# A change to a kernel

A Trainium2 kernel in Tile. Each change is traced through the code before it is run; then its result is given, and at the end why.

## The inputs

From the reference program:

~~~python
D_MODEL = 1024
BATCH = 1
SEQ = 512
DEPTH = 2
DEC_BATCH = 8
DEC_SEQ = 8
PAST_LEN = 4096
PAGE_SIZE = 128
D_INNER = 2 * D_MODEL
SSD_HEAD_DIM = 64
SSD_HEADS = D_INNER // SSD_HEAD_DIM
SSD_GROUPS = 8
SSD_HPG = SSD_HEADS // SSD_GROUPS
D_STATE = 128
CONV_W = 4
CONV_DIM = D_INNER + 2 * SSD_GROUPS * D_STATE
SSD_IN_DIM = D_INNER + CONV_DIM + SSD_HEADS
CHUNK = 128
POOL_WINDOWS = (2, 4, 8, 16)
N_POOL_GROUPS = len(POOL_WINDOWS)
D_POOL = D_MODEL
POOL_GROUP_DIM = D_POOL // N_POOL_GROUPS
MAX_WIN = max(POOL_WINDOWS)
D_FF = 2816
N_SSD_LAYERS = (DEPTH + 1) // 2
N_POOL_LAYERS = DEPTH // 2
EPS = 1e-6
kernel_name = 'ssd_pool_macaron_decode'
_drawn_inputs = setup_inputs
def setup_inputs(seed: int = 0) -> dict:
    key = jax.random.key(seed)
    ks = jax.random.split(key, 24)
    f32 = jnp.float32
    def nrm(k, shape, scale):
        return jax.random.normal(k, shape, f32) * scale
    dt0 = jnp.exp(jax.random.uniform(ks[13], (N_SSD_LAYERS, SSD_HEADS), f32, math.log(1e-3), math.log(0.1)))
    return {
        'x_prompt': nrm(ks[0], (BATCH, SEQ, D_MODEL), 1.0),
        'x_sample': nrm(ks[1], (DEC_BATCH, DEC_SEQ, D_MODEL), 1.0),
        'state_ssm': nrm(ks[2], (N_SSD_LAYERS, DEC_BATCH, SSD_HEADS, SSD_HEAD_DIM, D_STATE), 0.1),
        'state_conv': nrm(ks[3], (N_SSD_LAYERS, DEC_BATCH, CONV_W - 1, CONV_DIM), 1.0),
        'state_pool': nrm(ks[4], (N_POOL_LAYERS, DEC_BATCH, MAX_WIN - 1, D_POOL), 1.0),
        'ffn_norm': 1.0 + nrm(ks[5], (DEPTH, 2, D_MODEL), 0.02),
        'ffn_w_gate': nrm(ks[6], (DEPTH, 2, D_MODEL, D_FF), D_MODEL ** -0.5),
        'ffn_w_up': nrm(ks[7], (DEPTH, 2, D_MODEL, D_FF), D_MODEL ** -0.5),
        'ffn_w_down': nrm(ks[8], (DEPTH, 2, D_FF, D_MODEL), D_FF ** -0.5),
        'mix_norm': 1.0 + nrm(ks[9], (DEPTH, D_MODEL), 0.02),
        'ssd_w_in': nrm(ks[10], (N_SSD_LAYERS, D_MODEL, SSD_IN_DIM), D_MODEL ** -0.5),
        'ssd_conv_w': nrm(ks[11], (N_SSD_LAYERS, CONV_W, CONV_DIM), CONV_W ** -0.5),
        'ssd_conv_b': nrm(ks[12], (N_SSD_LAYERS, CONV_DIM), 0.02),
        'ssd_dt_bias': dt0 + jnp.log(-jnp.expm1(-dt0)),
        'ssd_a_log': jnp.log(jax.random.uniform(ks[14], (N_SSD_LAYERS, SSD_HEADS), f32, 1.0, 16.0)),
        'ssd_d': 1.0 + nrm(ks[15], (N_SSD_LAYERS, SSD_HEADS), 0.1),
        'ssd_norm': 1.0 + nrm(ks[16], (N_SSD_LAYERS, D_INNER), 0.02),
        'ssd_w_out': nrm(ks[17], (N_SSD_LAYERS, D_INNER, D_MODEL), D_INNER ** -0.5),
        'pool_w_in': nrm(ks[18], (N_POOL_LAYERS, D_MODEL, D_POOL), D_MODEL ** -0.5),
        'pool_w_group': nrm(ks[19], (N_POOL_LAYERS, N_POOL_GROUPS, POOL_GROUP_DIM, POOL_GROUP_DIM), POOL_GROUP_DIM ** -0.5),
        'pool_scale': 1.0 + nrm(ks[20], (N_POOL_LAYERS, D_POOL), 0.1),
        'pool_w_out': nrm(ks[21], (N_POOL_LAYERS, D_POOL, D_MODEL), D_POOL ** -0.5),
        'final_norm': 1.0 + nrm(ks[22], (D_MODEL,), 0.02),
    }
def setup_inputs(seed=0):
    import zlib
    import numpy as np
    out = dict(_drawn_inputs(seed))
    spreads = {}
    factors = {'ffn_norm': 3.669, 'ssd_norm': 11.97, 'final_norm': 7.942, 'pool_scale': 5.481}
    for name, (base, spread) in spreads.items():
        noise = np.random.default_rng([zlib.crc32(name.encode()), seed]).standard_normal(out[name].shape)
        drawn = base * np.exp(spread * noise) if base else spread * noise
        out[name] = __import__('jax').numpy.asarray(drawn.astype(out[name].dtype))
    for name, factor in factors.items():
        out[name] = (out[name] * factor).astype(out[name].dtype)
    return out
~~~

## The kernel

This version passes the check below. Parts that the changes do not touch are left out, as marked.

~~~python
from contextlib import ExitStack
import concourse.bass as bass
import concourse.tile as tile
from concourse import mybir
from concourse.masks import make_identity
from concourse._compat import with_exitstack
F32 = mybir.dt.float32
F32R = mybir.dt.float32r
AF = mybir.ActivationFunctionType
ALU = mybir.AluOpType
AX = mybir.AxisListType
PSUM = bass.MemoryType.PSUM
DRAM = bass.MemoryType.DRAM
P = 128
D = 1024
KD = D // P
SEQ = 512
NB = 8
NS = 8
T = SEQ + NB * NS
# ... lines 21 to 27 stand in the diff
CONV_DIM = 4096
HEADS = 32
DT0 = D_INNER + CONV_DIM
XW = 612
XS0 = SEQ + 3
XST = NS + 3
WINDOWS = (2, 4, 8, 16)
UB = 15
US0 = SEQ + UB
UST = NS + UB
UW = US0 + NB * UST + 1
# ... lines 39 to 41 left out
def trunk(ctx, tc, x_prompt, x_sample, state_ssm, state_conv, state_pool,
# ... lines 43 to 47 left out
    V, S, G, PE = nc.vector, nc.scalar, nc.gpsimd, nc.tensor
    const = ctx.enter_context(tc.tile_pool(name="const", bufs=1))
    res = ctx.enter_context(tc.tile_pool(name="res", bufs=1))
    raw = ctx.enter_context(tc.tile_pool(name="raw", bufs=2))
    spl = ctx.enter_context(tc.tile_pool(name="spl", bufs=6))
    sm = ctx.enter_context(tc.tile_pool(name="sm", bufs=2))
    dram = ctx.enter_context(tc.tile_pool(name="dram", bufs=1, space=DRAM))
    psum = {}
    def banks(n):
# ... lines 57 to 59 left out
        psum["acc"] = st.enter_context(tc.tile_pool(name="pa", bufs=n, space=PSUM, reuse_waits="tile"))
        psum["misc"] = st.enter_context(tc.tile_pool(name="pm", bufs=8 - 2 * n, space=PSUM, reuse_waits="tile"))
# ... lines 62 to 73 left out
    sqacc = res.tile([P, T], F32, name="sqacc")
# ... lines 75 to 78 left out
    xin = xs.enter_context(tc.tile_pool(name="xin", bufs=1, side="right", reuse_waits="tile"))
# ... lines 80 to 95 left out
    for hf in (0, 1):
        cs = slice(hf * 512, hf * 512 + 512)
        nc.sync.dma_start(out=xn[:, 0:4, cs], in_=x_prompt[0, :, cs].rearrange("(c p) d -> p c d", p=P))
        nc.sync.dma_start(out=xn[0:64, 4, cs], in_=x_sample.rearrange("b s d -> (b s) d")[:, cs])
    def first():
        for o, src, m in ((cols, rows, n), (cw, rows2, P)):
# ... lines 102 to 125 stand in the diff
            PE.matmul(out=pt[0:n, c:c + 1], lhsT=acc[:, t0:t0 + n], rhs=ones[:, 0:1], start=True, stop=True)
        m = sm.tile([P, 5], F32, name="rm")
        V.memset(m, 1.0)
        V.tensor_scalar(out=m[:, 0:4], in0=pt[:, 0:4], scalar1=1.0 / width, scalar2=EPS, op0=ALU.mult, op1=ALU.add)
        V.tensor_scalar(out=m[0:64, 4:5], in0=pt[0:64, 4:5], scalar1=1.0 / width, scalar2=EPS, op0=ALU.mult, op1=ALU.add)
        r = sm.tile([P, 5], F32, name="rr")
        V.reciprocal(out=r, in_=m)
        S.activation(out=r, in_=r, func=AF.Sqrt)
        t = sm.tile([P, 5], F32, name="rt")
        V.tensor_tensor(out=t, in0=r, in1=r, op=ALU.mult)
        V.tensor_tensor(out=t, in0=t, in1=m, op=ALU.mult)
        V.tensor_scalar(out=t, in0=t, scalar1=-0.5, scalar2=1.5, op0=ALU.mult, op1=ALU.add)
        V.tensor_tensor(out=r, in0=r, in1=t, op=ALU.mult)
        return r
    def rbcast(r):
        pt, pt2 = misc(), misc()
        for c, (t0, n) in enumerate(BLOCKS):
            o = pt[:, t0:t0 + n] if c < 4 else pt2[:, 0:n]
            PE.matmul(out=o, lhsT=r[0:n, c:c + 1].broadcast_to([n, P]), rhs=ident[0:n, 0:n], start=True, stop=True)
        return pt, pt2[:, 0:T - SEQ]
    def rnorm():
        r0, r1 = rbcast(rnat(sqacc, D))
        S.copy(out=rb[:, 0:SEQ], in_=r0)
        S.copy(out=rb[:, SEQ:T], in_=r1)
# ... lines 150 to 156 stand in the diff
        return hhi, hlo
    def wnorm(pool, fp, gname, g0):
        hh = {}
        for k, j in ((0, 0), (0, 1), (1, 0), (1, 1), (2, 0), (2, 1), (3, 0), (3, 1)):
            hh[k, j] = pool.tile([P, 7, HALF], F32R, name=f"wh{k}{j}")
        def fused(o, xs, g, sub):
            V.scalar_tensor_tensor(out=o, in0=xs, scalar=g, in1=sub, op0=ALU.mult, op1=ALU.subtract)
        def direct(slot, d0, h):
            for k in range(4):
                xs, g = halves(x[:, d0 + k])[:, h], col(gname, g0 + d0 + k)
                S.activation(out=hh[k, 0][:, slot], in_=xs, func=AF.Identity, scale=g)
                fused(hh[k, 1][:, slot], xs, g, hh[k, 0][:, slot].bitcast(F32))
# ... lines 169 to 177 left out
        for k in range(4):
            q = [fo[:, k, 0, 0], fo[:, k, 0, 1], fo[:, k, 1, 0], fo[:, k, 1, 1]] if k < 2 else [ee[2 * k - 4 + a][:, b] for a in range(2) for b in range(2)]
            t.append(dict(zip((3, 4, 5, 6), q)))
            x1, x2 = halves(x[:, k]), halves(x[:, 4 + k])
            g1, g2 = col(gname, g0 + k), col(gname, g0 + 4 + k)
            (G if k < 3 else V).tensor_tensor(out=t[k][3], in0=x1[:, 1], in1=x1[:, 0], op=ALU.subtract)
            S.activation(out=t[k][3], in_=t[k][3], func=AF.Identity, scale=g1)
            fused(t[k][4], x2[:, 1], g2, t[k][3])
            fused(t[k][6], x2[:, 0], g2, t[k][4])
            fused(t[k][5], x1[:, 0], g1, t[k][4])
            mixed(6, k)
        for slot in (4, 3, 5):
# ... lines 190 to 196 stand in the diff
        k = src.shape[1]
        hi, lo = w[:, 0, 0:k], w[:, 1, 0:k]
        if src.ndim == 4:
            hi, lo = [a.rearrange("p k (c f) -> p k c f", c=src.shape[2]) for a in (hi, lo)]
        S.copy(out=hi, in_=src)
        (eng or V).tensor_tensor(out=lo, in0=src, in1=hi.bitcast(F32), op=ALU.subtract)
        return w
    def load(src, shape):
        rw = raw.tile([P, 2048], F32, name="raw")
        n = shape[0] * shape[1]
        v = rw[:, 0:n].rearrange("p (k f) -> p k f", f=shape[1])
        nc.sync.dma_start(out=v, in_=src)
        return v
    def unit(src, eng=None):
        kn = src.shape[1]
        v = load(src, src.shape[1:])
        bl = [block(v[:, k:min(k + 4, kn)], eng) for k in range(0, kn, 4)]
        return [(bl[k // 4][:, 0, k % 4], bl[k // 4][:, 1, k % 4]) for k in range(kn)]
    def mm(pt, w, ahi, alo, ks, k0=0):
        n, kn = 0, len(ks)
        for k in ks:
            for lt, a in ((w[k][0], ahi), (w[k][0], alo), (w[k][1], ahi)):
                for h in range(2):
                    PE.matmul(out=pt[:, h, 0:HALF], lhsT=lt, rhs=a[:, k0 + k, h * HALF:(h + 1) * HALF],
                              start=n == 0, stop=n == 3 * kn - 1)
                n += 1
    def prep(wp, mats, n):
# ... lines 224 to 230 stand in the diff
            G.tensor_tensor(out=s[3], in0=blk[1], in1=s[1], op=ALU.subtract)
            st.append([blk[0], blk[1], blk[3], s[1], s[0], s[2], s[3]])
        w = {}
        for i in range(n):
# ... lines 235 to 241 stand in the diff
            pt = acc_tile()
            for m in range(2):
                wb = w[i, m] if (i, m) in w else block(st[m][i])
                n = 0
                for k in range(4):
                    for j, h in ((0, 0), (0, 1), (1, 0)):
                        PE.matmul(out=pt[:, m, 0:HALF], lhsT=wb[:, j, k], rhs=hh[k, h][:, slot], start=n == 0, stop=n == 11)
                        n += 1
            return pt[:, :, 0:HALF]
        def add(o, a, b, e=V):
            e.tensor_tensor(out=o, in0=a, in1=b, op=ALU.add)
        def scale(e, o, h):
            e.tensor_tensor(out=o, in0=o, in1=rb2[:, h:h + 1].broadcast_to(list(o.shape)), op=ALU.mult)
# ... lines 255 to 265 stand in the diff
        for m in range(2):
            eng.tensor_tensor(out=out[:, m, 1], in0=out[:, m, 1], in1=rb2, op=ALU.mult)
        done(1)
        c12 = out[:, :, 0, 1]
        add(c12, prod(6, 2), t5)
        scale(V, c12, 1)
        done(0)
    def kview(w):
        return w.rearrange("(k p) f -> p k f", p=P)
    def split(hi, lo, src, eng=None):
        S.copy(out=hi, in_=src)
        (eng or V).tensor_tensor(out=lo, in0=src, in1=hi.bitcast(F32), op=ALU.subtract)
    def add_x(d, pt, scale, last):
        if scale == 1.0:
            V.tensor_tensor(out=halves(x[:, d]), in0=pt[:, :, 0:HALF], in1=halves(x[:, d]), op=ALU.add)
        else:
            V.scalar_tensor_tensor(out=halves(x[:, d]), in0=pt[:, :, 0:HALF], scalar=scale, in1=halves(x[:, d]), op0=ALU.mult, op1=ALU.add)
        if last:
# ... lines 284 to 297 stand in the diff
                for g, ks in enumerate(order):
                    w = wb[g][h]
                    for k in ks:
                        ghi, glo = acts[k]
                        for lt, a in ((w[:, 0, k - min(ks)], ghi), (w[:, 0, k - min(ks)], glo), (w[:, 1, k - min(ks)], ghi)):
# ... lines 303 to 311 stand in the diff
        def start(p, n):
            return prep(fp, [load(w[:, :, p * 256:(p + 1) * 256], (8, 256)) for w in (wg, wu)], n)
        pre = start(0, 3)
        tail()
        with ExitStack() as hs:
# ... lines 317 to 322 stand in the diff
                o = fp.tile([P, 2, 2, 2, HALF], F32, name="fo")
                def gate(j):
                    aj, bj = o[:, 0, j].rearrange("p h t -> p (h t)"), o[:, 1, j].rearrange("p h t -> p (h t)")
                    S.activation(out=aj, in_=aj, func=AF.Silu)
# ... lines 327 to 340 stand in the diff
        gp = dst.enter_context(tc.tile_pool(name="ffg", bufs=3, reuse_waits="tile"))
        dp = dst.enter_context(tc.tile_pool(name="ffd", bufs=3, reuse_waits="tile"))
        fp = fst.enter_context(tc.tile_pool(name="ffn", bufs=1, reuse_waits="tile"))
        return dst, fst, (gp, dp, fp)
    def ssd(tail):
        win = kview(ssd_w_in[0])
        wout = kview(ssd_w_out[0])
        ystack = ExitStack()
        yp = ystack.enter_context(tc.tile_pool(name="sy", bufs=1, side="right", reuse_waits="tile"))
        with ExitStack() as st:
            hp = st.enter_context(tc.tile_pool(name="h", bufs=1, side="right", reuse_waits="tile"))
            rw = load(win[:, :, DT0:DT0 + HEADS], (8, HEADS))
            wdt = [block(rw[:, k:k + 4].unsqueeze(2).broadcast_to([P, 4, 4, HEADS])) for k in (0, 4)]
            wconv = {ct: unit(win[:, :, D_INNER + ct * P:D_INNER + ct * P + P], G) for ct in (16, 24)}
            tail()
            hhi, hlo = norm(hp, "mix", 0)
            sc = st.enter_context(tc.tile_pool(name="sc", bufs=1, reuse_waits="tile"))
# ... lines 358 to 368 left out
            G.memset(bmask, 1.0)
            for k in range(3):
                bm = bmask[32 * k:32 * (k + 1)]
                G.affine_select(out=bm, in_=bm, pattern=[[-NS, 4]], compare_op=ALU.is_ge, fill=0.0, base=0, channel_multiplier=1)
                G.affine_select(out=bm, in_=bm, pattern=[[NS, 4]], compare_op=ALU.is_ge, fill=0.0, base=NS - 1, channel_multiplier=-1)
            dp = st.enter_context(tc.tile_pool(name="dt", bufs=1, reuse_waits="tile"))
            gp = st.enter_context(tc.tile_pool(name="sg", bufs=1, reuse_waits="tile"))
# ... lines 376 to 382 stand in the diff
                ext = wk.tile([P, XW], F32, name="ext")
                es = ext[:, XS0:XS0 + NB * XST].rearrange("p (b e) -> p b e", e=XST)
                G.memset(ext[:, 0:3], 0.0)
                G.tensor_copy(out=es[:, :, 0:3], in_=cst[:, ct].rearrange("p (b e) -> p b e", e=3))
                V.tensor_tensor(out=ext[:, 3:3 + HALF], in0=pt[:, 0, 0:HALF], in1=rb[:, 0:HALF], op=ALU.mult)
                V.tensor_tensor(out=ext[:, 3 + HALF:XS0], in0=pt[:, 1, 0:TAIL], in1=rb[:, HALF:SEQ], op=ALU.mult)
                V.tensor_tensor(out=es[:, :, 3:XST], in0=pt[:, 1, TAIL:HALF].rearrange("p (b e) -> p b e", e=NS),
                                in1=rb[:, SEQ:T].rearrange("p (b e) -> p b e", e=NS), op=ALU.mult)
                G.tensor_copy(out=tails[:, ct, 0:3], in_=ext[:, SEQ:SEQ + 3])
                G.tensor_copy(out=tails[:, ct, 3:27].rearrange("p (b e) -> p b e", e=3), in_=es[:, :, XST - 3:XST])
                a = wk.tile([P, XW], F32, name="cacc")
                n = XS0 + NB * XST - 3
                S.activation(out=a[:, 0:n], in_=ext[:, 0:n], func=AF.Identity, scale=cw[:, ct:ct + 1], bias=col("cb", ct))
                for k in range(1, 4):
# ... lines 397 to 407 stand in the diff
                nc.sync.dma_start(out=cf, in_=state_conv[0].rearrange("b t c -> (b t) c")[:, q * 1024:(q + 1) * 1024])
                pt = misc()
                for i in range(8):
# ... lines 411 to 417 stand in the diff
            pt = misc()
            PE.transpose(out=pt[:, 0:3], in_=vrow.rearrange("i c h -> i (c h)"), identity=ident[0:3, 0:3])
            hv = dp.tile([P, 3], F32, name="hv")
            V.tensor_copy(out=hv, in_=pt[:, 0:3])
            aneg = dp.tile([P, 1], F32, name="aneg")
            S.activation(out=aneg, in_=hv[:, 1:2], func=AF.Exp)
            V.tensor_scalar(out=aneg, in0=aneg, scalar1=-1.0, scalar2=None, op0=ALU.mult)
            idh = dp.tile([64, HEADS], F32, name="idh")
            V.tensor_reduce(out=idh, in_=ident[0:64, 0:64].rearrange("h (q j) -> h j q", q=2), axis=AX.X, op=ALU.add)
            sel = dp.tile([64, 2, 64], F32, name="sel")
            s2 = dp.tile([64, 2], F32, name="s2")
            mh = dp.tile([64, 16], F32, name="mh")
            V.tensor_reduce(out=s2, in_=idh.rearrange("h (a b) -> h b a", b=2), axis=AX.X, op=ALU.add)
            V.tensor_reduce(out=mh, in_=idh.rearrange("h (a b) -> h a b", b=2), axis=AX.X, op=ALU.add)
            V.tensor_copy(out=sel, in_=bc(s2, 64))
# ... lines 433 to 441 stand in the diff
                for t0, n, o in ((c * P, P, 0), (SEQ + 32 * c, 32, P)):
                    if t0 >= T:
                        continue
                    while n:
                        h = t0 // HALF
                        k = min(n, (h + 1) * HALF - t0)
                        V.tensor_tensor(out=v[ps, o:o + k], in0=pd[ps, h, t0 - h * HALF:t0 - h * HALF + k], in1=rb[ps, t0:t0 + k], op=ALU.mult)
                        t0, n, o = t0 + k, n - k, o + k
            pre = {}
            for ct in (16, 24):
                pre[ct] = conv_in(ct)
# ... lines 453 to 455 left out
            V.tensor_scalar(out=u, in0=e, scalar1=2.0, scalar2=None, op0=ALU.add)
# ... lines 457 to 459 left out
            V.tensor_scalar(out=q, in0=e, scalar1=1.0 / 17, scalar2=1.0 / 15, op0=ALU.mult, op1=ALU.add)
            for k in (13, 11, 9, 7, 5, 3, 1):
                V.tensor_tensor(out=q, in0=q, in1=e, op=ALU.mult)
                V.tensor_scalar(out=q, in0=q, scalar1=1.0 / k, scalar2=None, op0=ALU.add)
            V.scalar_tensor_tensor(out=q, in0=q, scalar=2.0, in1=u, op0=ALU.mult, op1=ALU.mult)
            V.scalar_tensor_tensor(out=q, in0=v, scalar=0.0, in1=q, op0=ALU.max, op1=ALU.add)
            V.tensor_scalar(out=v, in0=q, scalar1=aneg, scalar2=None, op0=ALU.mult)
# ... lines 467 to 473 stand in the diff
                    nc.scalar.dma_start(out=dst[:, c * P:(c + 1) * P], in_=src[32 * c:32 * c + 32, 0:P])
# ... lines 475 to 481 stand in the diff
            S.activation(out=wd, in_=wd, func=AF.Exp)
            V.tensor_tensor(out=wd, in0=wd, in1=q, op=ALU.mult)
            S.activation(out=e, in_=ac, func=AF.Exp)
# ... lines 485 to 487 left out
            for r in range(2):
                ps = slice(32 * r, 32 * r + 32)
                V.tensor_tensor(out=rhs[ps, :, 4 * r:4 * r + 4], in0=e[ps, P + NS - 1:LW:NS].unsqueeze(1).broadcast_to([32, 16, 4]), in1=bc(mh[ps], 4), op=ALU.mult)
# ... lines 491 to 513 left out
            def stack(pt, src):
                s3 = wk.tile([P, 2, 3, 32], F32, name="s3", bufs=1)
                G.tensor_copy(out=s3, in_=src[:, SEQ:T].rearrange("p (q s) -> p q s", q=2).unsqueeze(2).broadcast_to([P, 2, 3, 32]))
                for q in range(2):
                    PE.transpose(out=pt[0:96, q * P:(q + 1) * P], in_=s3[:, q].rearrange("p a s -> p (a s)"), identity=ident)
# ... lines 519 to 525 stand in the diff
                for q in range(2):
                    pt = misc()
                    for i in range(4):
                        PE.transpose(out=pt[:, i * P:(i + 1) * P], in_=nat[:, 4 * q + i], identity=ident)
                    S.copy(out=h0t[:, 4 * q:4 * q + 4], in_=pt.rearrange("p (b n) -> p b n", n=P))
                m = wk.tile([P, 2, T], F32, name="m", bufs=1)
                nc.sync.dma_start(out=m, in_=ad[h0:h0 + 2].unsqueeze(0).broadcast_to([P, 2, T]))
                eb = wk.tile([P, T - P], F32, name="eb", bufs=1)
                for h2 in range(2):
                    nc.sync.dma_start(out=eb[64 * h2:64 * h2 + 64], in_=ed[h0 + h2:h0 + h2 + 1, P:T].broadcast_to([64, T - P]))
                mp = m[:, :, 0:SEQ].rearrange("p h (c l) -> p h c l", l=P)
# ... lines 537 to 593 left out
                fin = wk.tile([P, P], F32, name="fin")
                S.copy(out=fin, in_=pt[:, 0:P])
                nc.sync.dma_start(out=ssm_p[0, 0, h0:h0 + 2].rearrange("h p n -> (h p) n"), in_=fin)
                for q in range(2):
                    pt = misc()
                    PE.matmul(out=pt, lhsT=xw3[:, q].rearrange("s h p -> s (h p)"), rhs=bblk[:, q].rearrange("s b n -> s (b n)"), start=True, stop=True)
                    for i in range(4):
                        b = 4 * q + i
                        V.scalar_tensor_tensor(out=nat[:, b], in0=nat[:, b], scalar=decp[:, pr, b:b + 1], in1=pt[:, i * P:(i + 1) * P], op0=ALU.mult, op1=ALU.add)
                nc.sync.dma_start(out=ssm_s[0, :, h0:h0 + 2].rearrange("b h p n -> (h p) b n"), in_=nat)
            def conv_state(q):
                ncv = dp.tile([27, 2, 512], F32, name="crow")
                for a in range(2):
                    pt = misc()
                    for i in range(4):
                        PE.transpose(out=pt[0:27, i * P:(i + 1) * P], in_=tails[:, 8 * q + 4 * a + i], identity=ident)
                    S.copy(out=ncv[:, a], in_=pt[0:27])
                cs = slice(q * 1024, (q + 1) * 1024)
# ... lines 612 to 634 stand in the diff
                bblk = gp.tile([96, 2, 4, P], F32R, name="bblk")
                cbs = gp.tile([P, T], F32, name="cbs")
                pt = misc()
                for c in range(4):
                    PE.transpose(out=pt[:, c * P:(c + 1) * P], in_=bt[:, c * P:(c + 1) * P], identity=ident)
                S.copy(out=bnat, in_=pt.rearrange("s (c n) -> s c n", n=P))
                pt = misc()
                stack(pt, bt)
                S.copy(out=bns, in_=pt[0:96, 0:2 * P].rearrange("s (q n) -> s q n", q=2))
                S.copy(out=bsp.bitcast(F32R), in_=bns)
                V.tensor_tensor(out=bsp[32:64].bitcast(F32R), in0=bns[32:64], in1=bsp[32:64], op=ALU.subtract)
                for q in range(2):
                    G.tensor_tensor(out=bblk[:, q], in0=bsp[:, q:q + 1].broadcast_to([96, 4, P]), in1=bc(bmask, P), op=ALU.mult)
                pt = misc()
                for c in range(4):
                    PE.matmul(out=pt[:, c * P:(c + 1) * P], lhsT=bt[:, c * P:(c + 1) * P], rhs=ctl[:, c * P:(c + 1) * P], start=True, stop=True)
                S.copy(out=cbs[:, 0:SEQ], in_=pt)
# ... lines 652 to 687 stand in the diff
        win, wout = kview(pool_w_in[0]), kview(pool_w_out[0])
        mstack = ExitStack()
        mp = mstack.enter_context(tc.tile_pool(name="pm", bufs=1, side="right", reuse_waits="tile"))
        with ExitStack() as st:
            hp = st.enter_context(tc.tile_pool(name="h", bufs=1, side="right", reuse_waits="tile"))
            tail()
            pp = st.enter_context(tc.tile_pool(name="pl", bufs=1, reuse_waits="tile"))
            wk = st.enter_context(tc.tile_pool(name="plw", bufs=2, reuse_waits="tile"))
            hhi, hlo = norm(hp, "mix", KD)
            prow = pp.tile([NB * UB, D], F32, name="prow")
# ... lines 698 to 712 left out
            def group(gk, xhi, xlo):
                wgv = kview(pool_w_group[0, gk])
                for j in range(2):
                    f = 2 * gk + j
                    pt = acc_tile()
                    mm(pt, unit(wgv[:, :, j * P:(j + 1) * P]), xhi, xlo, range(2))
                    S.activation(out=halves(mhi[:, f % 4]), in_=pt[:, :, 0:HALF], func=AF.Identity, scale=col("ps", f))
                    V.scalar_tensor_tensor(out=halves(mlo[:, f % 4]), in0=pt[:, :, 0:HALF], scalar=col("ps", f), in1=halves(mhi[:, f % 4].bitcast(F32)),
                                           op0=ALU.mult, op1=ALU.subtract)
            prev = []
            for gk in (3, 2, 1, 0):
# ... lines 724 to 749 left out
                        s = wk.tile([P, UW], F32, name="ws")
# ... lines 751 to 761 left out
                if gk in (2, 1):
                    if gk == 2:
                        mhi = mp.tile([P, 4, T], F32R, name="mhi")
                        mlo = mp.tile([P, 4, T], F32R, name="mlo")
                    group(*prev.pop(0))
            for d in range(KD):
                pd = acc_tile()
                mm(pd, unit(wout[:, 4:8, d * P:(d + 1) * P]), mhi, mlo, (2, 3, 0, 1))
                add_x(d, pd, 1.0, False)
            mhi = mp.tile([P, 4, T], F32R, name="mhi")
            mlo = mp.tile([P, 4, T], F32R, name="mlo")
            for a in prev:
                group(*a)
# ... lines 775 to 781 stand in the diff
    ost = ExitStack()
    def output():
        op = ost.enter_context(tc.tile_pool(name="out", bufs=1, side="right", reuse_waits="tile"))
        wk = ost.enter_context(tc.tile_pool(name="outw", bufs=2, side="right", reuse_waits="tile"))
        yn.append(op.tile([P, 5, D], F32, name="yn"))
        def put(d):
            xg = wk.tile([P, T], F32, name="xg")
            V.tensor_scalar(out=xg, in0=x[:, d], scalar1=col("fin", d), scalar2=None, op0=ALU.mult)
            pt, pt2 = misc(), misc()
            for c, (t0, n) in enumerate(BLOCKS):
                o = pt[0:n, c * P:(c + 1) * P] if c < 4 else pt2[0:n, 0:P]
                PE.transpose(out=o, in_=xg[:, t0:t0 + n], identity=ident)
# ... lines 794 to 800 stand in the diff
                    if c % 2:
                        S.activation(out=y, in_=y, func=AF.Identity, scale=r[0:n, c:c + 1])
                    else:
                        V.tensor_scalar(out=y, in0=y, scalar1=r[0:n, c:c + 1], scalar2=None, op0=ALU.mult)
                    dst = y_prompt[0, t0:t0 + n] if c < 4 else y_sample.rearrange("b s d -> (b s) d")
                    nc.sync.dma_start(out=dst, in_=y)
        return put
    dst, fst, pools = ffn_pools()
    fin = ffn(0, 0, pools, first)
    fst.close()
    def end():
        fin()
        dst.close()
        banks(2)
# ... lines 815 to 822 stand in the diff
    dst, fst, pools = ffn_pools()
    ffn(1, 1, pools, lambda: fin2(pools[1]), output)()
    ost.close()
    fst.close()
    dst.close()
# ... lines 828 to 834 left out
def kernel(**inputs):
# ... lines 836 to 839 left out
    arrays, args = {}, []
    for name in _INS:
        a = np.ascontiguousarray(inputs[name])
        arrays[f"in_{name}"] = a
        args.append(nc.dram_tensor(f"in_{name}", a.shape, mybir.dt.from_np(a.dtype), kind="ExternalInput").ap())
    for i, shape in enumerate(_OUTS):
        args.append(nc.dram_tensor(f"out_{i}", shape, F32, kind="ExternalOutput").ap())
# ... lines 847 to 850 left out
~~~

## The check

Each version is built for the chip and then run in the instruction-level simulator with its race detector on. The run must end, and the outputs must be finite and agree with the reference within bounds. A version can fail by a data race, a semaphore race, a deadlock, NaN or inf, wrong values, a read of memory that it has not written, or a refusal by the build. The simulator fills memory that was never written with NaN and refuses most reads of bytes that still belong to an earlier tile. Tile gives a tile its slot at its first write; tiles of one tag take their slots in the order in which the code first writes them, while other ready work may be reordered; a deadlock over slots is found when the kernel is built.

## Change 1, to the kernel above

~~~diff
--- before.py
+++ after.py
@@ -21,7 +21,6 @@
 HALF = T // 2
 TAIL = SEQ - HALF
 EPS = 1e-6
-DORD = (0, 4, 1, 5, 2, 6, 3, 7)
 BLOCKS = [(c * P, P) for c in range(4)] + [(SEQ, NB * NS)]
 D_FF = 2816
 D_INNER = 2048
@@ -102,24 +101,26 @@
             pt = misc()
             PE.transpose(out=pt[:, 0:m], in_=src[0:m], identity=ident[0:m, 0:m])
             V.tensor_copy(out=o, in_=pt[:, 0:m])
-        for d in DORD:
+        for d in range(KD):
             pt = acc_tile()
             pf = pt.rearrange("p b t -> p (b t)")
             for c, (t0, w) in enumerate(BLOCKS):
                 PE.transpose(out=pf[:, t0:t0 + w], in_=xn[0:w, c, d * P:(d + 1) * P], identity=ident[0:w, 0:w])
-            V.tensor_copy(out=x[:, d], in_=pf[:, 0:T])
-            sumsq(d)
+            if d % 2:
+                S.copy(out=x[:, d], in_=pf[:, 0:T])
+            else:
+                V.tensor_copy(out=x[:, d], in_=pf[:, 0:T])
         xs.close()
     def col(name, i):
         j = vec[name] + i
         return cols[:, j:j + 1]
-    def sumsq(d):
+    def sumsq(d, eng=None):
         if d == 0:
             S.activation(out=sqacc, in_=x[:, 0], func=AF.Square)
         else:
-            sq = sm.tile([P, T], F32, name="sq", bufs=1)
+            sq = sm.tile([P, T], F32, name="sq", bufs=2)
             S.activation(out=sq, in_=x[:, d], func=AF.Square)
-            (V if d == DORD[-1] else G).tensor_tensor(out=sqacc, in0=sqacc, in1=sq, op=ALU.add)
+            (eng or (V if d == KD - 1 else G)).tensor_tensor(out=sqacc, in0=sqacc, in1=sq, op=ALU.add)
     def rnat(acc, width):
         pt = misc()
         for c, (t0, n) in enumerate(BLOCKS):
@@ -150,7 +151,7 @@
     def norm(pool, gname, g0):
         hhi = pool.tile([P, KD, T], F32R, name="hhi")
         hlo = pool.tile([P, KD, T], F32R, name="hlo")
-        for d in DORD:
+        for d in range(KD):
             S.activation(out=hhi[:, d], in_=x[:, d], func=AF.Identity, scale=col(gname, g0 + d))
             V.scalar_tensor_tensor(out=hlo[:, d], in0=x[:, d], scalar=col(gname, g0 + d), in1=hhi[:, d].bitcast(F32), op0=ALU.mult, op1=ALU.subtract)
         rnorm()
@@ -190,7 +191,6 @@
             for k in range(4):
                 mixed(slot, k)
         direct(2, 4, 1)
-        rnorm()
         return hh
     def block(src, eng=None, pool=None):
         w = (pool or spl).tile([P, 2, 4, P], F32R, name="wb")
@@ -224,7 +224,7 @@
         st = []
         for v in mats:
             blk = [v[:, 0:4, 0:P], v[:, 4:8, 0:P], v[:, 0:4, P:2 * P], v[:, 4:8, P:2 * P]]
-            s = [wp.tile([P, 4, P], F32, name="ws", bufs=6) for _ in range(4)]
+            s = [wp.tile([P, 4, P], F32, name="ws", bufs=4) for _ in range(4)]
             G.tensor_tensor(out=s[0], in0=blk[2], in1=blk[3], op=ALU.add)
             G.tensor_tensor(out=s[1], in0=s[0], in1=blk[0], op=ALU.subtract)
             G.tensor_tensor(out=s[2], in0=blk[2], in1=blk[0], op=ALU.subtract)
@@ -235,7 +235,7 @@
             for m, src in enumerate(st):
                 w[i, m] = block(src[i])
         return st, w
-    def wino(wp, pre, out, hh, done, eng):
+    def wino(wp, pre, out, hh, done, eng, late):
         st, w = pre
         e1, e4, u2, t5 = [wp.tile([P, 2, HALF], F32, name=n) for n in ("e1", "e4", "u2", "t5")]
         def prod(i, slot):
@@ -255,11 +255,15 @@
         S.copy(out=e1, in_=prod(0, 0))
         c11 = out[:, :, 0, 0]
         add(c11, prod(1, 1), e1)
-        scale(V, c11, 0)
         S.copy(out=e4, in_=prod(2, 6))
         add(u2, prod(3, 4), e1)
+        if not late:
+            scale(V, c11, 0)
         add(e4, e4, u2, G)
         add(t5, prod(4, 3), u2)
+        if late:
+            late()
+            scale(V, c11, 0)
         p7 = prod(5, 5)
         add(out[:, :, 1, 0], p7, e4)
         add(out[:, :, 1, 1], p7, t5)
@@ -284,14 +288,13 @@
             sumsq(d)
     def down(dp, wv, k0, kn, acts, order, scale, last, out=None, lo_eng=None):
         order = [order[n:n + 4] for n in range(0, kn, 4)]
-        for d in range(0, KD // 2):
+        for d in range(0, KD, 2):
             wb = []
             for ks in order:
-                rw = dp.tile([P, 4, 2, P], F32, name="rd", bufs=2)
+                rw = dp.tile([P, 4, 2 * P], F32, name="rd", bufs=2)
                 a, n = min(ks), len(ks)
-                for h in range(2):
-                    nc.sync.dma_start(out=rw[:, 0:n, h], in_=wv[:, k0 + a:k0 + a + n, (d + 4 * h) * P:(d + 4 * h + 1) * P])
-                wb.append([block(rw[:, 0:n, h], lo_eng, dp) for h in range(2)])
+                nc.sync.dma_start(out=rw[:, 0:n], in_=wv[:, k0 + a:k0 + a + n, d * P:(d + 2) * P])
+                wb.append([block(rw[:, 0:n, h * P:(h + 1) * P], lo_eng, dp) for h in range(2)])
             for h in range(2):
                 pd = acc_tile()
                 n = 0
@@ -303,9 +306,9 @@
                             for q in range(2):
                                 PE.matmul(out=pd[:, q, 0:HALF], lhsT=lt, rhs=a[:, q * HALF:(q + 1) * HALF], start=n == 0, stop=n == 3 * kn - 1)
                             n += 1
-                add_x(d + 4 * h, pd, scale, last)
+                add_x(d + h, pd, scale, last)
                 if out:
-                    out(d + 4 * h)
+                    out(d + h)
     def ffn(i, s, pools, tail, out=None):
         gp, dp, fp = pools
         wg, wu, wd = kview(ffn_w_gate[i, s]), kview(ffn_w_up[i, s]), kview(ffn_w_down[i, s])
@@ -317,6 +320,8 @@
             hp = hs.enter_context(tc.tile_pool(name="h", bufs=1, side="right", reuse_waits="tile"))
             hh = wnorm(hp, fp, "ffn", (2 * i + s) * KD)
             g = {}
+            for d in range(KD):
+                sumsq(d, G if d % 2 else V)
             for p in range(11):
                 ghi = gp.tile([P, 2, T], F32R, name="ghi")
                 glo = gp.tile([P, 2, T], F32R, name="glo")
@@ -327,14 +332,14 @@
                     V.tensor_tensor(out=bj, in0=bj, in1=aj, op=ALU.mult)
                     split(ghi[:, j], glo[:, j], bj)
                     g[2 * p + j] = ghi[:, j], glo[:, j]
-                wino(fp, pre or start(p, 0), o, hh, gate, V if p == 10 else G)
+                wino(fp, pre or start(p, 0), o, hh, gate, V if p == 10 else G, None if p else rnorm)
                 pre = None
                 if p % 2 == 0 and 0 < p < 10:
                     k0 = 2 * p - 4
                     down(dp, wd, k0, 4, [g[k0 + k] for k in range(4)], (0, 1, 2, 3), 0.5, False, lo_eng=G)
-        def finish():
+        def finish(last=True):
             o = out() if out else None
-            down(dp, wd, 16, 6, [g[k] for k in range(16, 22)], (0, 1, 2, 3, 5, 4), 0.5, True, o)
+            down(dp, wd, 16, 6, [g[k] for k in range(16, 22)], (0, 1, 2, 3, 5, 4), 0.5, last, o)
         return finish
     def ffn_pools():
         dst, fst = ExitStack(), ExitStack()
@@ -376,7 +381,7 @@
             wk = st.enter_context(tc.tile_pool(name="swk", bufs=2, reuse_waits="tile"))
             def proj(c0, w=None):
                 pt = acc_tile()
-                mm(pt, w or unit(win[:, :, c0:c0 + P], G), hhi, hlo, DORD)
+                mm(pt, w or unit(win[:, :, c0:c0 + P], G), hhi, hlo, range(KD))
                 return pt
             def conv_in(ct):
                 pt = proj(D_INNER + ct * P, wconv.pop(ct, None))
@@ -397,11 +402,6 @@
                     V.scalar_tensor_tensor(out=a[:, 0:n], in0=ext[:, k:k + n], scalar=cw[:, k * 32 + ct:k * 32 + ct + 1], in1=a[:, 0:n],
                                            op0=ALU.mult, op1=ALU.add)
                 return a
-            def conv(ct, dst):
-                a = pre.pop(ct, None) or conv_in(ct)
-                S.activation(out=dst[:, 0:SEQ], in_=a[:, 0:SEQ], func=AF.Silu)
-                S.activation(out=dst[:, SEQ:T].rearrange("p (b e) -> p b e", e=NS),
-                             in_=a[:, XS0:XS0 + NB * XST].rearrange("p (b e) -> p b e", e=XST)[:, :, 0:NS], func=AF.Silu)
             for q in range(4):
                 crow = dp.tile([27, 2, 512], F32, name="crow")
                 cf = crow[0:24].rearrange("t a b -> t (a b)")
@@ -411,7 +411,7 @@
                     PE.transpose(out=pt[:, i * 24:(i + 1) * 24], in_=cf[:, i * P:(i + 1) * P], identity=ident[0:24, 0:24])
                 S.copy(out=cst[:, q * 8:(q + 1) * 8], in_=pt[:, 0:192].rearrange("p (i t) -> p i t", t=24))
             pd = acc_tile()
-            mm(pd, [(wdt[k // 4][:, 0, k % 4], wdt[k // 4][:, 1, k % 4]) for k in range(8)], hhi, hlo, DORD)
+            mm(pd, [(wdt[k // 4][:, 0, k % 4], wdt[k // 4][:, 1, k % 4]) for k in range(8)], hhi, hlo, range(KD))
             vrow = dp.tile([3, 4, HEADS], F32, name="vrow")
             for i, src in enumerate((ssd_dt_bias, ssd_a_log, ssd_d)):
                 nc.scalar.dma_start(out=vrow[i:i + 1], in_=src.unsqueeze(1).broadcast_to([1, 4, HEADS]))
@@ -433,9 +433,8 @@
             rhs = dp.tile([64, 16, NB], F32, name="rhs")
             G.memset(rhs, 0.0)
             LW = P + 32
-            def t128(name):
-                return dp.tile([P, LW], F32, name=name)
-            v, e, u, q = t128("v"), t128("e"), t128("u"), t128("q")
+            tt = wk.tile([P, NB, P], F32, name="nat").rearrange("p b n -> p (b n)")
+            v, e, u, q, ac, wd = [tt[:, i * LW:(i + 1) * LW] for i in range(6)]
             V.memset(v[64:P, P:LW], 0.0)
             for c in range(4):
                 ps = slice(32 * c, 32 * c + 32)
@@ -467,7 +466,6 @@
             G.memset(e, 1.0)
             G.memset(e[:, 0:1], 0.0)
             G.memset(e[:, P:LW:NS], 0.0)
-            ac = t128("ac")
             V.tensor_tensor_scan(out=ac, data0=e, data1=v, initial=0.0, op0=ALU.mult, op1=ALU.add)
             def spill(dst, src):
                 for c in range(4):
@@ -475,7 +473,6 @@
                 for c in range(2):
                     nc.scalar.dma_start(out=dst[:, SEQ + 32 * c:SEQ + 32 * c + 32], in_=src[32 * c:32 * c + 32, P:LW])
             spill(ad, ac)
-            wd = t128("wd")
             V.tensor_scalar(out=wd[:, 0:P], in0=ac[:, 0:P], scalar1=ac[:, P - 1:P], scalar2=-1.0, op0=ALU.subtract, op1=ALU.mult)
             acs = ac[:, P:LW].rearrange("h (c l) -> h c l", l=NS)
             V.tensor_tensor(out=wd[:, P:LW].rearrange("h (c l) -> h c l", l=NS), in0=acs[:, :, NS - 1:NS].broadcast_to(list(acs.shape)), in1=acs, op=ALU.subtract)
@@ -519,7 +516,7 @@
             def pair(g, j, bt, ctl, bnat, bblk, cbs, xst, zs, yt):
                 h0 = 4 * g + 2 * j
                 pr = 2 * g + j
-                nat = wk.tile([P, NB, P], F32, name="nat", bufs=1)
+                nat = wk.tile([P, NB, P], F32, name="nat")
                 sv = state_ssm[0, :, h0:h0 + 2].rearrange("b h p n -> (h p) b n")
                 nc.sync.dma_start(out=nat, in_=sv)
                 h0t = wk.tile([P, NB, P], F32, name="h0t", bufs=1)
@@ -612,23 +609,17 @@
                 nf = ncv.rearrange("t a b -> t (a b)")
                 nc.sync.dma_start(out=conv_p[0, 0, :, cs], in_=nf[0:3])
                 nc.sync.dma_start(out=conv_s[0].rearrange("b t c -> (b t) c")[:, cs], in_=nf[3:27])
-            def outproj(k0, kn, ynhi, ynlo):
-                for d in range(KD):
+            def outproj(k0, kn, ds):
+                for d in ds:
                     pd = acc_tile()
-                    mm(pd, unit(wout[:, k0:k0 + kn, d * P:(d + 1) * P], G), ynhi, ynlo, range(kn), k0 % 4)
-                    add_x(d, pd, 1.0, k0 + kn == 16)
-            prev = None
-            for g in range(8):
-                if g % 2 == 0:
-                    ynh = yp.tile([P, 4, T], F32R, name="ynhi")
-                    ynl = yp.tile([P, 4, T], F32R, name="ynlo")
-                bt = gp.tile([P, T], F32, name="bt")
-                ctl = gp.tile([P, T], F32, name="ctl")
-                conv(16 + g, bt)
-                conv(24 + g, ctl)
-                if g == 7:
-                    conv_state(2)
-                    conv_state(3)
+                    mm(pd, unit(wout[:, k0:k0 + kn, d * P:(d + 1) * P], G), ynh, ynl, range(kn), k0 % 4)
+                    add_x(d, pd, 1.0, False)
+            def silu(ct, dst):
+                a = pre.pop(ct)
+                S.activation(out=dst[:, 0:SEQ], in_=a[:, 0:SEQ], func=AF.Silu)
+                S.activation(out=dst[:, SEQ:T].rearrange("p (b e) -> p b e", e=NS),
+                             in_=a[:, XS0:XS0 + NB * XST].rearrange("p (b e) -> p b e", e=XST)[:, :, 0:NS], func=AF.Silu)
+            def group(bt, ctl):
                 bnat = gp.tile([P, 4, P], F32, name="bnat")
                 bns = gp.tile([96, 2, P], F32, name="bns")
                 bsp = gp.tile([96, 2, P], F32, name="bsp")
@@ -652,36 +643,68 @@
                 pt = misc()
                 PE.matmul(out=pt[0:64, 0:64], lhsT=bt[:, SEQ:T], rhs=ctl[:, SEQ:T], start=True, stop=True)
                 S.copy(out=cbs[0:64, SEQ:T], in_=pt[0:64, 0:64])
-                ys = []
+                return bnat, bblk, cbs
+            def gsum(ys):
+                gacc = wk.tile([P, T], F32, name="gacc", bufs=1)
+                S.activation(out=gacc, in_=ys[0], func=AF.Square)
+                sq = sm.tile([P, T], F32, name="sq", bufs=2)
+                S.activation(out=sq, in_=ys[1], func=AF.Square)
+                G.tensor_tensor(out=gacc, in0=gacc, in1=sq, op=ALU.add)
+                return rnat(gacc, 256)
+            def gnorm(g, ys, r):
+                rg = rbcast(r)
+                for j in range(2):
+                    for cs, r_ in zip((slice(0, SEQ), slice(SEQ, T)), rg):
+                        V.scalar_tensor_tensor(out=ys[j][:, cs], in0=ys[j][:, cs], scalar=col("sn", 2 * g + j), in1=r_, op0=ALU.mult, op1=ALU.mult)
+                    split(ynh[:, 2 * (g % 2) + j], ynl[:, 2 * (g % 2) + j], ys[j])
+            ys = None
+            for g in range(8):
+                bt = gp.tile([P, T], F32, name="bt")
+                ctl = gp.tile([P, T], F32, name="ctl")
+                silu(16 + g, bt)
+                silu(24 + g, ctl)
+                if g == 7:
+                    conv_state(2)
+                    conv_state(3)
+                args = (bt, ctl) + group(bt, ctl)
+                xz, nys = [], []
+                def run(j):
+                    yt = wk.tile([P, T], F32, name="yt")
+                    if g % 2 == 0 and g:
+                        outproj(2 * g - 4, 4, range(4 * j, 4 * j + 4))
+                    pair(g, j, *args, *xz[j], yt)
+                    nys.append(yt)
+                    if j == 0 and g < 7:
+                        for ct in (17 + g, 25 + g):
+                            pre[ct] = conv_in(ct)
                 for j in range(2):
                     xst = wk.tile([P, T], F32, name="xst")
-                    conv(2 * g + j, xst)
+                    pre[2 * g + j] = conv_in(2 * g + j)
+                    silu(2 * g + j, xst)
                     if 2 * g + j in (9, 15):
                         conv_state(g // 5)
                     pz = proj((2 * g + j) * P)
                     zs = wk.tile([P, T], F32, name="zs")
                     V.tensor_tensor(out=halves(zs), in0=pz[:, :, 0:HALF], in1=rb2, op=ALU.mult)
                     S.activation(out=zs, in_=zs, func=AF.Silu)
-                    yt = wk.tile([P, T], F32, name="yt")
-                    pair(g, j, bt, ctl, bnat, bblk, cbs, xst, zs, yt)
-                    ys.append(yt)
-                gacc = wk.tile([P, T], F32, name="gacc", bufs=1)
-                S.activation(out=gacc, in_=ys[0], func=AF.Square)
-                sq = sm.tile([P, T], F32, name="sq", bufs=1)
-                S.activation(out=sq, in_=ys[1], func=AF.Square)
-                G.tensor_tensor(out=gacc, in0=gacc, in1=sq, op=ALU.add)
-                rg = rbcast(rnat(gacc, 256))
-                for j in range(2):
-                    for cs, r_ in zip((slice(0, SEQ), slice(SEQ, T)), rg):
-                        V.scalar_tensor_tensor(out=ys[j][:, cs], in0=ys[j][:, cs], scalar=col("sn", 2 * g + j), in1=r_, op0=ALU.mult, op1=ALU.mult)
-                    split(ynh[:, 2 * (g % 2) + j], ynl[:, 2 * (g % 2) + j], ys[j])
-                if prev:
-                    outproj(*prev)
-                    prev = None
-                if g % 2 or g == 6:
-                    prev = (12, 2, ynh, ynl) if g == 6 else (14, 2, ynh, ynl) if g == 7 else (2 * g - 2, 4, ynh, ynl)
+                    xz.append((xst, zs))
+                    if g and j == 0:
+                        r = gsum(ys)
+                    if g and j == (g < 7):
+                        if g % 2:
+                            ynh = yp.tile([P, 4, T], F32R, name="ynhi")
+                            ynl = yp.tile([P, 4, T], F32R, name="ynlo")
+                        gnorm(g - 1, ys, r)
+                    if g == 7:
+                        run(j)
+                if g < 7:
+                    run(0)
+                    run(1)
+                ys = nys
+            gnorm(7, ys, gsum(ys))
+            outproj(12, 2, range(KD))
         def finish(dp):
-            down(dp, wout, 14, 2, [(ynh[:, k], ynl[:, k]) for k in (2, 3)], (0, 1), 1.0, True)
+            down(dp, wout, 14, 2, [(ynh[:, k], ynl[:, k]) for k in (2, 3)], (0, 1), 1.0, False)
             ystack.close()
         return finish
     def pool(tail):
@@ -775,7 +798,7 @@
             nc.sync.dma_start(out=pool_p[0, 0], in_=npp)
             nc.sync.dma_start(out=pool_s[0].rearrange("b t c -> (b t) c"), in_=nps)
         def finish(dp):
-            down(dp, wout, 0, 4, [(mhi[:, k], mlo[:, k]) for k in range(4)], (2, 3, 0, 1), 1.0, True)
+            down(dp, wout, 0, 4, [(mhi[:, k], mlo[:, k]) for k in range(4)], (2, 3, 0, 1), 1.0, False)
             mstack.close()
         return finish
     yn = []
@@ -794,7 +817,7 @@
             ds = slice(d * P, (d + 1) * P)
             S.copy(out=yn[0][:, 0:4, ds], in_=pt.rearrange("t (c d) -> t c d", d=P))
             S.copy(out=yn[0][0:64, 4, ds], in_=pt2[0:64, 0:P])
-            if d == DORD[-1]:
+            if d == KD - 1:
                 r = rnat(sqacc, D)
                 for c, (t0, n) in enumerate(BLOCKS):
                     y = yn[0][0:n, c]
@@ -815,8 +838,8 @@
     fin2 = ssd(end)
     banks(3)
     dst, fst, pools = ffn_pools()
-    fin = ffn(0, 1, pools, lambda: fin2(pools[1]))
-    fin = ffn(1, 0, pools, fin)
+    fin1 = ffn(0, 1, pools, lambda: fin2(pools[1]))
+    fin = ffn(1, 0, pools, lambda: fin1(False))
     fst.close()
     fin2 = pool(end)
     banks(3)
~~~

### Trace

1. Hunks in the diff's order.
 - `DORD` is deleted. Loops in `first`, `norm`, `proj` and the `dt` projection use `range(KD)`.
 - `first` alternates S and V for the copy into `x`, and its `sumsq` call is gone. `sumsq` gains `eng`. Tag `sq` goes from 1 to 2 buffers.
 - `wnorm` loses its `rnorm()`.
 - `prep`: tag `ws` goes from `bufs=6` to `bufs=4`.
 - `wino` gains `late`, which runs `rnorm` after `prod(4, 3)` and before the first `scale`.
 - `down`: adjacent pairs `d`, `d+1`, one DMA into `rd` of `[P, 4, 2 * P]`.
 - `ffn`: eight `sumsq` calls after `wnorm`. `finish(last=True)`.
 - `ssd`: `conv` is replaced by `silu`/`conv_in`. `v,e,u,q,ac,wd` become slices of a `nat` tile. `nat` gets the pool's 2 buffers. The group loop is software-pipelined.
 - Callers: `finish` in `ssd` and `pool` passes `False`, and `fin1(False)` is used.

2. `DORD` removal. Every printed use is replaced: `if d == DORD[-1]` in `put` becomes `KD - 1`, and `down` now emits 0,1,...,7, so the last `out(d + h)` is d=7, matching the test. In `sumsq`, `d == 0` initialises `sqacc` and comes first in each loop. This closes.

3. Sum of squares. Does each `rnorm` or `rnat(sqacc, D)` have a matching sum? For the FFNs the loop `for d in range(KD): sumsq(d, G if d % 2 else V)` precedes `wino(..., rnorm)` at p=0. For the mixers, `end()` calls `fin()` with `last=True`, so `add_x` does the sums before `norm`. For the output, `ffn(1, 1, ...)()` also defaults to `True`. `fin1(False)` feeds an FFN that sums for itself. Values agree.

4. `late`. At p=0 `scale(V, c11, 0)` moves after `late()`, and the other users of `rb2` follow it: `done(1)` and `scale(V, c12, 1)`. The products before it use unnormalised `hh` and never read `rb`. Closed by `late()` standing directly above `scale`.

5. `ws` with four slots. `prep` runs `for v in mats` with two matrices, so one call creates eight `ws` tiles. Name them A0..A3 for m=0 and B0..B3 for m=1. The printed list is `[blk[0], blk[1], blk[3], s[1], s[0], s[2], s[3]]`, so st index 3 is s1, 4 is s0, 5 is s2, 6 is s3.
 - A0 is written by `G.tensor_tensor(out=s[0]...)`, then A1 from A0, A2, and A3 from A1. Four slots are now taken.
 - The next first write is B0, and it needs one of the four released.
 - Readers outside `prep`: A1 in `block(st[0][3])`, A0 in `block(st[0][4])`, A2 in `block(st[0][5])`, A3 in `block(st[0][6])`. All of them are in `prod`, since early blocks are made only for `range(n)` with n of 3 or 0, and indices 0 to 2 are raw blocks.

6. Question: can the blocks drain A before B is needed? `prod` runs `for m in range(2): wb = w[i, m] if (i, m) in w else block(st[m][i])`, and the calls are `prod(0,0)`, `prod(1,1)`, `prod(2,6)`, `prod(3,4)`, `prod(4,3)`, `prod(5,5)`, `prod(6,2)`. The `wb` tiles of `spl` are therefore first written in the order (0,m0),(0,m1),(1,m0),(1,m1),(2,m0),(2,m1),(3,m0),(3,m1),(4,m0),(4,m1), and so on.
 - Indices 0 to 2 read the raw loads only and proceed.
 - (3,m0) reads A1. With A3 computed, A1 is released: one free slot.
 - B0 takes that slot.
 - (3,m1) reads B1. B1 needs a further slot, with A0, A2, A3 and B0 holding all four.
 - A0 is released only after (4,m0), A2 after (5,m0), A3 after (6,m0). B0 is itself read by the B1 write and by (4,m1).
 - (4,m0) writes a `wb` tile that stands after (3,m1) in its tag's order, so it cannot take its slot first.
 So B1 waits for A0's release, that waits for block (4,m0), that waits for block (3,m1), and that waits for B1. This is a closed cycle.

7. Could other freedom break it? Reordering of ready work does not help, because both orders involved are the tag orders of `ws` and `wb`. Slots chosen from any free one were already granted in step 6. The six `wb` slots do not matter, since the order is the obstacle. A strict rotation over slots would be worse: B0 itself would want A0's slot.

8. Test against the old count. With six slots, B0 and B1 take slots five and six at once. B2 takes A1's slot after (3,m0), and B3 takes A0's after (4,m0), in time for (5,m1) and (6,m1). Five would also go through: B0 free, B1 after (3,m0). Four is exactly one short, which agrees with the original passing.

9. The trip affected first is p=0, `start(0, 3)`, in the first FFN: its first three index pairs are preblocked, and index 3 then stops. Each later p would stop likewise. It happens on any schedule.

10. `down`. `rw[:, 0:n]` is `[P, n, 256]` and the source slice `d * P:(d + 2) * P` matches it. `h * P` selects the half that goes to `add_x(d + h, ...)`. Correct.

11. `ssd` pipeline. `pre` holds 16 and 24 at the start; `run(0)` at g adds 17+g and 25+g, popped by the next trip's `silu`. Two `cacc` results are pending, equal to the two buffers. `ynh` is created at odd g; `outproj(2 * g - 4, ...)` at g=2,4,6 gives k0=0,4,8 after `gnorm(g - 1)` filled the block. At g=7 `gnorm(6)` and `gnorm(7)` fill indices 0 to 3, for `outproj(12, 2)` and `finish` on 14 and 15. `yt` of the previous group is consumed by `gnorm` before `run(0)` writes a new one.

12. `nat` slices: 6 × 160 = 960 columns of 1024, each F32 and on matching partitions. The reads of `v` in columns P:LW on partitions 64 to 127 are covered by the memset. No fault appears in the printed lines.

13. Weighing. The only fault found is the `ws` slot cycle. It is found while slots are assigned, before any instruction runs, and it does not depend on timing. The forecast is a deadlock at the build.

Verdict before the run: it deadlocks (chance of passing: 4 in 100).

### Result

The version deadlocked.

~~~text
DeadlockException: Deadlock detected!
Tile raw_590 (needed by I-591, InstDMACopy from kernel.py::208) is waiting for a slot of tag 'raw' (without tag= or offset=, a tile's tag is its name) of pool 'raw' (bufs=2); all of that tag's slots are held by raw_118, raw_588.
Tile ws_129 (needed by I-133, InstTensorTensor from kernel.py::229) is waiting for a slot of tag 'ws' (without tag= or offset=, a tile's tag is its name) of pool 'ffn' (bufs=4); all of that tag's slots are held by ws_120, ws_122, ws_123, ws_128.
Tile wb_1180 (needed by I-1181, InstTensorCopy from kernel.py::201) is waiting for a slot of tag 'wb' (without tag= or offset=, a tile's tag is its name) of pool 'ffd' (bufs=3); all of that tag's slots are held by wb_1117, wb_1120, wb_1177.
Tile rd_1295 (needed by I-1296, InstDMACopy from kernel.py::296) is waiting for a slot of tag 'rd' (without tag= or offset=, a tile's tag is its name) of pool 'ffd' (bufs=2); all of that tag's slots are held by rd_1175, rd_1235.
Tile rm_6621 (needed by I-6622, InstMemset from kernel.py::129) is waiting for a slot of tag 'rm' (without tag= or offset=, a tile's tag is its name) of pool 'sm' (bufs=2); all of that tag's slots are held by rm_4651, rm_5895.
If the tiles on a line above must be live at the same time, raise bufs= for their tag or give some of them another tag.
  line 870, in kernel: with tile.TileContext(nc) as tc:
~~~

## Trying a fix

Step 6 found this cycle: `ws_129` is B1, needed by I-133, while `ws_120`, `ws_122`, `ws_123` and `ws_128` are A0, A2, A3 and B0. `bufs=4` set it off. One more slot for B1 is needed, as step 8 counts; the other lines likely wait behind it.

~~~diff
--- before.py
+++ after.py
@@ -225,5 +225,5 @@
         for v in mats:
             blk = [v[:, 0:4, 0:P], v[:, 4:8, 0:P], v[:, 0:4, P:2 * P], v[:, 4:8, P:2 * P]]
-            s = [wp.tile([P, 4, P], F32, name="ws", bufs=4) for _ in range(4)]
+            s = [wp.tile([P, 4, P], F32, name="ws", bufs=5) for _ in range(4)]
             G.tensor_tensor(out=s[0], in0=blk[2], in1=blk[3], op=ALU.add)
             G.tensor_tensor(out=s[1], in0=s[0], in1=blk[0], op=ALU.subtract)
~~~

With five slots B1 takes the one that A1 leaves after block (3,m0). Block (4,m0) then frees A0 for B2, and block (4,m1) frees B0 for B3, so both tag orders advance. The patch adds 2048 bytes per partition; with the second `sq` of 2304 bytes, the FFN stands 256 bytes above the original on these two tags. Space, or a later slot wait hidden behind this one, is the remaining risk, and a pass is more likely. Chance of passing: 80 in 100.

The patched version passed the check.

The run confirms that five slots suffice, as step 8 counted; the patched version was not run on a chip. The patch cures the fault for the check and adds no order. It gives up half of the saving on `ws`: one slot, 2048 bytes per partition. The pass shows that the space held and that the other lines' waits are gone; the `late` and `ssd` hunks passed with it, none tested alone.

## Why change 1 failed

The rule is from the check's text: tiles of one tag are first written in code order. The waiting tile needs one held slot that can come free without it: a slot whose last reader writes a tile that stands, in its own tag's order, behind a reader of the waiting tile cannot. That the order of `wb` closes the cycle follows from the code; the message does not name it. Before the change, `bufs=6` gave the second matrix's first two tiles slots without any release in the first call of `prep`.

On a chip. The build stops while the instructions are being ordered, so no program exists and nothing reaches a chip.

The trace in hindsight. The forecast was right. Steps 5 and 6 decided it: they predicted the holding set and the tile that waits, and the message agrees.

Step 4 is false in one detail: it lists `done(1)` among the users of `rb2`, but `done` is `gate`, whose printed lines never read `rb2`. The user there is the `eng.tensor_tensor(..., in1=rb2)` of the loop above `done(1)`; it too stands after `late()`, so the step's conclusion holds.

Recounted: 6 × 160 = 960 columns of 1024 in step 12, eight `ws` tiles per `prep`, and `outproj` at k0 = 0, 4, 8 then 12. Step 8's claim that five slots would go through is borne out by the patched version. The failing build settled nothing about the `late` or `ssd` hunks; the patched version carries them through the check, which agrees with steps 4 and 11 without testing either hunk alone.

To carry over. When `bufs` of a tag is cut, list its tiles in order of first write with the reader that frees each. Check, for each tile that must wait, that at least one held slot can come free without it: none of that slot's remaining readers may depend on the waiting tile, for example through data, by writing a tile that stands behind it in its own tag's order, or by standing behind one of its readers in another tag's order. The other slots may stay held; with `bufs=5`, A0 still stays held until after (3,m1), and B1 takes A1's slot.
